# A change to a kernel

A Trainium2 kernel in Tile. Each change is traced through the code before it is run; then its result is given, and at the end why.

## The inputs

From the reference program:

~~~python
D_MODEL = 1024
BATCH = 1
SEQ = 256
DEPTH = 1
CHUNK = 64
MEM_LEN = 256
POOL_GROUPS = 4
POOL_WIDTH = 512
POOL_GROUP_DIM = POOL_WIDTH // POOL_GROUPS
POOL_WINDOWS = (2, 4, 8, 16)
CONV_WIDTH = 512
DW_WIDTH = 31
ATTN_HEADS = 4
ATTN_HEAD_DIM = 128
ATTN_WIDTH = ATTN_HEADS * ATTN_HEAD_DIM
N_BRANCH = 3
COL_POOL = POOL_WIDTH
COL_CONV = COL_POOL + 2 * CONV_WIDTH
COL_Q = COL_CONV + ATTN_WIDTH
IN_COLS = COL_Q + N_BRANCH * D_MODEL
N_EXPERTS = 32
TOP_K = 4
D_FF = D_MODEL
SWIGLU_LIMIT = 7.0
SWIGLU_ALPHA = 1.702
MOE_BLOCK = 256
LN_EPS = 1e-5
DEEPNORM_ALPHA = (2.0 * DEPTH) ** 0.25
DEEPNORM_BETA = (8.0 * DEPTH) ** -0.25
kernel_name = "hybrid_pool_conv_memattn_moe_deepnorm"
_first_inputs = setup_inputs
_narrow_inputs = setup_inputs
~~~

The reference program's inputs, by name, type and shape:

~~~text
x: float32 [1, 256, 1024]
mem: float32 [1, 256, 1024]
mem_ln_g: float32 [1024]
mem_ln_b: float32 [1024]
w_in: float32 [1, 1024, 5120]
b_in: float32 [1, 5120]
pool_w: float32 [1, 4, 128, 128]
pool_scale: float32 [1, 512]
pool_proj: float32 [1, 512, 1024]
conv_dw: float32 [1, 31, 512]
conv_dw_b: float32 [1, 512]
conv_ln_g: float32 [1, 512]
conv_ln_b: float32 [1, 512]
conv_pw: float32 [1, 512, 1024]
conv_pw_b: float32 [1, 1024]
w_kv: float32 [1, 1024, 1024]
attn_o: float32 [1, 512, 1024]
w_out: float32 [1, 1024, 1024]
b_out: float32 [1, 1024]
ln1_g: float32 [1, 1024]
ln1_b: float32 [1, 1024]
router_w: float32 [1, 1024, 32]
router_b: float32 [1, 32]
exp_up: float32 [1, 32, 1024, 2048]
exp_up_b: float32 [1, 32, 2048]
exp_down: float32 [1, 32, 1024, 1024]
exp_down_b: float32 [1, 32, 1024]
ln2_g: float32 [1, 1024]
ln2_b: float32 [1, 1024]
~~~

## The kernel

This version passes the check below.

~~~python
from contextlib import ExitStack
from itertools import islice
import concourse.bass as bass
import concourse.tile as tile
from concourse import mybir
from concourse._compat import with_exitstack
F32 = mybir.dt.float32
F32R = mybir.dt.float32r
BF = mybir.dt.bfloat16
I32 = mybir.dt.int32
U32 = mybir.dt.uint32
AF = mybir.ActivationFunctionType
OP = mybir.AluOpType
AX = mybir.AxisListType
D = 1024
T = 256
NT = T // 128
KT = D // 128
NE = 32
TOPK = 4
FF = 1024
SLOT = 2048
RING = 19
TAPS = 31
NF = 34
NCONT = 8
AHEAD = 3
CAP = 64
LATE = 9
RESID = 20
WARM = 10
MEMC = 3
SHARE = 896
EPS = 1e-5
ALPHA = 2.0 ** 0.25
LIMIT = 7.0
SWISH = 1.702
SCALE = 128 ** -0.5
V_BIN = 0
V_PSC = 40
V_DW = 44
V_DWB = V_DW + 4 * TAPS
V_CG = V_DWB + 4
V_CB = V_CG + 4
V_PWB = V_CB + 4
V_MG = V_PWB + 8
V_MB = V_MG + 8
V_L1G = V_MB + 8
V_L1B = V_L1G + 8
V_N = V_L1B + 8
@with_exitstack
def trunk(ctx: ExitStack, tc: tile.TileContext, A, out):
    nc = tc.nc
    ctx.enter_context(tc.manual_schedule())
    fix = ctx.enter_context(tc.tile_pool(name="fix", bufs=1))
    ring = ctx.enter_context(tc.tile_pool(name="ring", bufs=1))
    wk = ctx.enter_context(tc.tile_pool(name="wk", bufs=1))
    pspool = ctx.enter_context(tc.tile_pool(name="ps", bufs=1, space=bass.MemoryType.PSUM))
    banks = [0, 0, 8]
    def bank(shape=(128, 512)):
        banks[0] += 1
        banks[1] += 1
        return pspool.tile(list(shape), F32, name=f"bank{banks[1]}", tag=f"b{banks[0] % banks[2]}")
    free = list(range(RING))
    counter = [0]
    def take(slot, dt=F32):
        counter[0] += 1
        if isinstance(slot, str):
            return wk.tile([128, SLOT], dt, name=f"r{counter[0]}", tag=slot)
        return ring.tile([128, SLOT], dt, name=f"r{counter[0]}", tag=f"r{slot}")
    spare = {"X": 24, "Y": NF + 12 * NE, "A": NF + KT, "D": NF}
    idle = ["X"]
    stash = []
    wanted = [0]
    def release(slot):
        if isinstance(slot, str):
            idle.append(slot)
        elif wanted[0]:
            wanted[0] -= 1
            stash.append(slot)
        else:
            free.append(slot)
    plan = []
    wf = A["w_front"]
    for i in range(NF):
        plan.append(("f", i))
    for e in range(NE + 1):
        if e < NE:
            for k in range(KT):
                plan.append(("u", e, k))
        if e > 0:
            for k in range(4):
                plan.append(("d", e - 1, k))
    loaded = {}
    pos = [0]
    def fetch(key, slot):
        t = take(slot)
        if key == ("f", 1):
            for h in range(2):
                nc.sync.dma_start(t[:, h * 1024:(h + 1) * 1024], wf[1][:, h * 1024:(h + 1) * 1024])
        elif key[0] == "f":
            nc.sync.dma_start(t, wf[key[1]])
        elif key[0] == "u":
            nc.sync.dma_start(t, A["exp_up"][key[1], key[2] * 128:(key[2] + 1) * 128, :])
        else:
            nc.sync.dma_start(
                t.rearrange("p (k n) -> p k n", k=2),
                A["exp_down"][key[1], key[2] * 256:(key[2] + 1) * 256, :].rearrange("(k p) n -> p k n", p=128))
        return t, slot
    def pump(end=len(plan)):
        while pos[0] < end:
            fit = [t for t in idle if pos[0] < spare[t]]
            if fit:
                idle.remove(fit[0])
            elif not free:
                return
            key = plan[pos[0]]
            loaded[key] = fetch(key, fit[0] if fit else free.pop(0))
            pos[0] += 1
    def lend(name):
        idle.append(name)
        pump()
    def weight(key):
        if key not in loaded:
            pump()
        return loaded[key][0]
    def done(key):
        release(loaded.pop(key)[1])
        pump()
    held = [free.pop() for _ in range(NCONT + 2 * AHEAD)]
    cont = {}
    def hold(name, dt=F32):
        slot = held.pop(0)
        cont[name] = slot
        return take(slot, dt)
    def drop(*names):
        for n in names:
            held.append(cont.pop(n))
    def give(*names):
        for n in names:
            free.append(cont.pop(n))
        pump()
    parts_slots = [(held.pop(), held.pop()) for _ in range(AHEAD)]
    parts = {}
    def cut(hi, lo, src, eng=None):
        nc.scalar.copy(hi, src)
        (eng or nc.vector).tensor_sub(lo, src, hi.bitcast(F32))
    nextp = [1]
    def prep():
        i = nextp[0]
        nextp[0] += 1
        raw = weight(("f", i))
        hs, ls = parts_slots[i % AHEAD]
        h, l = take(hs, F32R), take(ls, F32R)
        if i == 1:
            for n in range(2):
                sl = slice(n * 1024, (n + 1) * 1024)
                cut(h[:, sl], l[:, sl], raw[:, sl])
        else:
            nc.scalar.copy(h, raw)
            for eng, sl in ((nc.vector, slice(0, SHARE)), (nc.gpsimd, slice(SHARE, SLOT))):
                eng.tensor_sub(l[:, sl], raw[:, sl], h[:, sl].bitcast(F32))
        parts[i] = (h, l)
        done(("f", i))
    def part(i, k):
        while nextp[0] < min(i + AHEAD, NF):
            prep()
        h, l = parts.pop(i)
        return h.rearrange("p (k n) -> p k n", k=k), l.rearrange("p (k n) -> p k n", k=k)
    def mm3(ps, a, b, first, last):
        nc.tensor.matmul(ps, a[0], b[0], start=first, stop=False)
        nc.tensor.matmul(ps, a[0], b[1], start=False, stop=False)
        nc.tensor.matmul(ps, a[1], b[0], start=False, stop=last)
    xraw = hold("xT")
    xT = xraw.rearrange("p (k t) -> p k t", k=KT)
    w0 = hold("w0")
    HALF = SLOT // 2
    seed = fix.tile([128, 1], F32, name="seed")
    nc.vector.memset(seed, 0.0)
    nc.scalar.activation(seed, seed, AF.Sigmoid)
    xsrc = A["xT"].rearrange("p k t -> p (k t)")
    for h in range(4):
        sl = slice(h * HALF // 2, (h + 1) * HALF // 2)
        nc.sync.dma_start(w0[:, sl], wf[0][:, sl])
        nc.scalar.dma_start(xraw[:, sl], xsrc[:, sl])
    pos[0] = 1
    pump(3)
    vec = fix.tile([128, V_N], F32, name="vec")
    nc.scalar.dma_start(vec, A["vec"])
    mem = wk.tile([128, NT, D], F32, name="mem", tag="Y")
    nc.sync.dma_start(mem, A["mem"].rearrange("(b p) d -> p b d", p=128))
    pump()
    rw = fix.tile([128, KT, NE], F32, name="rw")
    nc.sync.dma_start(rw, A["router_w"].rearrange("(k p) e -> p k e", p=128))
    rb = fix.tile([128, NE], F32, name="rb")
    nc.sync.dma_start(rb, bass.AP(tensor=A["router_b"].tensor, offset=A["router_b"].offset, ap=[[0, 128], [1, NE]]))
    cons = fix.tile([128, 128 + NE], F32, name="cons")
    nc.sync.dma_start(cons, A["cons"])
    ratio = fix.tile([128, 4, 16], F32, name="ratio")
    nc.sync.dma_start(ratio, A["ratio"])
    ident = fix.tile([128, 128], F32, name="ident")
    nc.scalar.dma_start(ident, A["ident"])
    tri = fix.tile([128, 128], BF, name="tri")
    ones = fix.tile([128, 128], BF, name="ones")
    sel = fix.tile([96, NE], BF, name="sel")
    onesm = fix.tile([128, 128], F32, name="onesm")
    iota_i = wk.tile([128, 4, CAP], I32, name="iota_i", tag="B")
    iota = fix.tile([128, 4, CAP], F32, name="iota")
    iota_e = fix.tile([128, NE], F32, name="iota_e")
    nc.vector.memset(onesm, 1.0 / 512)
    def warm(n):
        ps = bank()
        for _ in range(n):
            nc.tensor.matmul(ps[:, 0:128], onesm, onesm, start=True, stop=True)
    warm(WARM)
    nc.gpsimd.iota(iota_i, pattern=[[CAP, 4], [1, CAP]], base=1, channel_multiplier=0)
    nc.gpsimd.tensor_copy(iota, iota_i)
    nc.gpsimd.memset(ones, 1.0)
    nc.gpsimd.tensor_scalar(iota_e, iota[:, 0, 0:NE], -1.0, None, op0=OP.add)
    def vcol(i):
        return vec[:, i:i + 1]
    def rsqrt_steps(y, v, t):
        nc.vector.tensor_scalar(t.bitcast(I32), v.bitcast(I32), 1, None, op0=OP.logical_shift_right)
        yield
        nc.vector.tensor_scalar(y.bitcast(I32), t.bitcast(I32), -1.0, float(0x5F3759DF), op0=OP.mult, op1=OP.add)
        yield
        for _ in range(3):
            nc.vector.tensor_mul(t, y, y)
            yield
            nc.vector.scalar_tensor_tensor(t, t, -0.5, v, op0=OP.mult, op1=OP.mult)
            yield
            nc.vector.scalar_tensor_tensor(y, t, 1.5, y, op0=OP.add, op1=OP.mult)
            yield
    def rsqrt_col(y, v, t):
        h, q = t[:, 0:1], t[:, 1:2]
        nc.vector.tensor_scalar(q.bitcast(I32), v.bitcast(I32), 1, None, op0=OP.logical_shift_right)
        yield
        nc.vector.tensor_scalar(h, v, -0.5, None, op0=OP.mult)
        nc.vector.tensor_scalar(y.bitcast(I32), q.bitcast(I32), -1.0, float(0x5F3759DF), op0=OP.mult, op1=OP.add)
        yield
        for _ in range(3):
            nc.vector.scalar_tensor_tensor(q, y, h, y, op0=OP.mult, op1=OP.mult)
            yield
            nc.vector.scalar_tensor_tensor(y, q, 1.5, y, op0=OP.add, op1=OP.mult)
            yield
    def both(*gens):
        gens = list(gens)
        while gens:
            gens = [g for g in gens if next(g, "end") != "end"]
    def norm_tiles(name):
        return [wk.tile([128, NT] + dims, F32, name=name + str(i)) for i, dims in enumerate(([2, 6], [2], [5]))]
    def row_norm(b, st, mv, r1):
        nc.vector.bn_aggr(mv[:, b, :], st[:, b])
        yield
        nc.vector.tensor_scalar(r1[:, b, 0:1], mv[:, b, 1:2], EPS, None, op0=OP.add)
        yield
        yield from rsqrt_col(r1[:, b, 1:2], r1[:, b, 0:1], r1[:, b, 2:4])
        nc.vector.scalar_tensor_tensor(r1[:, b, 4:5], mv[:, b, 0:1], -1.0, r1[:, b, 1:2], op0=OP.mult, op1=OP.mult)
    xh = hold("xh", F32R)
    xl = hold("xl", F32R)
    c1 = hold("h")
    hpad = c1[:, :4 * 286].rearrange("p (c t) -> p c t", c=4)
    sgs = c1[:, 1144:1144 + 512].rearrange("p (c t) -> p c t", c=2)
    nc.vector.memset(hpad[:, :, 0:30], 0.0)
    c2 = hold("acc")
    acc = c2[:, :1024].rearrange("p (c t) -> p c t", c=4)
    sq = c2[:, 1024:].rearrange("p (c t) -> p c t", c=4)
    for h in range(4):
        sl = slice(h * HALF // 2, (h + 1) * HALF // 2)
        cut(xh[:, sl], xl[:, sl], xraw[:, sl])
    xs = (xh.rearrange("p (k t) -> p k t", k=KT), xl.rearrange("p (k t) -> p k t", k=KT))
    def pick(p, k, sl):
        return p[0][:, k, sl], p[1][:, k, sl]
    EV = slice(0, T)
    def cols_unit(i, act_parts, nk=KT, n=2):
        w = part(i, nk)
        out_ = []
        for j in range(0, n, 2):
            ps = bank((128, 2, T))
            for c in range(2):
                for k in range(nk):
                    mm3(ps[:, c, :], pick(w, k, slice((j + c) * 128, (j + c + 1) * 128)), pick(act_parts, k, EV),
                        k == 0, k == nk - 1)
            out_.append(ps)
        return out_
    def taps():
        for cs in ((0, 1), (2, 3)):
            for j in range(TAPS):
                for c in cs:
                    src = hpad[:, c, j:j + T]
                    w = vcol(V_DW + c * TAPS + j)
                    if j == 0:
                        nc.vector.tensor_scalar(acc[:, c, :], src, w, vcol(V_DWB + c), op0=OP.mult, op1=OP.add)
                    else:
                        nc.vector.scalar_tensor_tensor(acc[:, c, :], src, w, acc[:, c, :], op0=OP.mult, op1=OP.add)
                    yield
    conv_steps = taps()
    def conv(n):
        for _ in range(n):
            if next(conv_steps, "end") == "end":
                return
    for c in range(4):
        if c == 0:
            prep()
            w = w0.rearrange("p (k n) -> p k n", k=KT)
            ps = [bank((128, 2, T)) for _ in range(2)]
            for k in range(KT):
                for j in range(2):
                    nc.tensor.matmul(ps[j][:, 0, :], w[:, k, j * 128:(j + 1) * 128], xT[:, k, :], start=k == 0,
                                     stop=k == KT - 1)
            pa, pg = ps[0][:, 0, :], ps[1][:, 0, :]
            prep()
        else:
            ps, = cols_unit(c, xs)
            pa, pg = ps[:, 0, :], ps[:, 1, :]
        if c == MEMC:
            tiles = norm_tiles("m")
            for b in range(NT):
                for n in range(2):
                    nc.vector.bn_stats(tiles[0][:, b, n, :], mem[:, b, n * 512:(n + 1) * 512])
            both(row_norm(0, *tiles), row_norm(1, *tiles), islice(conv_steps, 8))
            for b in range(NT):
                nc.vector.tensor_scalar(mem[:, b, :], mem[:, b, :], tiles[1][:, b, 0:1], tiles[2][:, b, 1:2],
                                        op0=OP.subtract, op1=OP.mult)
        sg = sgs[:, c % 2, :]
        nc.scalar.activation(sg, pg, AF.Sigmoid, bias=vcol(V_BIN + 8 + c))
        nc.vector.scalar_tensor_tensor(hpad[:, c, 30:286], pa, vcol(V_BIN + 4 + c), sg, op0=OP.add,
                                       op1=OP.mult)
        if c > 0:
            conv(8 if c < 3 else 0)
    drop("xT", "w0")
    u = hold("u")[:, :1088].rearrange("p (g t) -> p g t", g=4)
    nc.vector.memset(u[:, :, 0:16], 0.0)
    for i in range(2):
        ps, = cols_unit(4 + i, xs)
        for c in range(2):
            g = 2 * i + c
            nc.scalar.activation(u[:, g, 16:272], ps[:, c, :], AF.Identity, bias=vcol(V_BIN + g))
        conv(6 if i else 2)
    pw = wk.tile([128, 4, 128], F32, name="pw", tag="A")
    nc.gpsimd.dma_start(pw, A["pool_w"].rearrange("g c d -> c g d"))
    mraw = wk.tile([128, SLOT], F32, name="memT", tag="D")
    memT = mraw.rearrange("p (k m) -> p k m", k=KT)
    mh, ml = hold("mh", F32R), hold("ml", F32R)
    for i in range(4):
        ps = bank((128, 2, T))
        for c in range(2):
            k = 2 * i + c
            for b in range(NT):
                nc.tensor.transpose(ps[:, c, b * 128:(b + 1) * 128], mem[:, b, k * 128:(k + 1) * 128], ident)
        for c in range(2):
            k = 2 * i + c
            nc.scalar.activation(memT[:, k, :], ps[:, c, :], AF.Identity, bias=vcol(V_MB + k), scale=vcol(V_MG + k))
        cut(mh[:, i * 512:(i + 1) * 512], ml[:, i * 512:(i + 1) * 512], mraw[:, i * 512:(i + 1) * 512])
    ms = (mh.rearrange("p (k m) -> p k m", k=KT), ml.rearrange("p (k m) -> p k m", k=KT))
    lend("Y")
    sums = wk.tile([128, SLOT], F32, name="sums", tag="D")
    sa = sums[:, :1088].rearrange("p (g t) -> p g t", g=4)
    sb = sums[:, 1088:1904].rearrange("p (g t) -> p g t", g=3)
    c7 = hold("qk")
    qT = c7[:, :1024].rearrange("p (h t) -> p h t", h=4)
    kT = c7[:, 1024:].rearrange("p (h t) -> p h t", h=4)
    for i in range(2):
        ps, = cols_unit(6 + i, xs)
        for c in range(2):
            h = 2 * i + c
            nc.scalar.activation(qT[:, h, :], ps[:, c, :], AF.Identity, bias=vcol(V_BIN + 12 + h))
        if i == 0:
            src = u
            for l in range(1, 5):
                g0 = l - 1
                s0 = 2 ** l if l < 4 else 16
                st = 2 ** (l - 1)
                dst = sa[:, g0:] if l % 2 else sb[:, l - 2:]
                src = src[:, 1:] if l > 1 else src
                nc.vector.tensor_add(dst[:, :, s0:272], src[:, :, s0:272], src[:, :, s0 - st:272 - st])
                src = dst
            for g in range(4):
                win = sa[:, g] if g % 2 == 0 else sb[:, g - 1]
                nc.vector.tensor_mul(win[:, 16:32], win[:, 16:32], ratio[:, g, :])
                nc.vector.scalar_tensor_tensor(u[:, g, 16:272], win[:, 16:272], 0.5 ** (g + 1), u[:, g, 16:272],
                                               op0=OP.mult, op1=OP.subtract)
        else:
            conv(6)
    def y_parts(src, name):
        t = hold(name, F32R)
        cut(t[:, :1024], t[:, 1024:], src)
        return t[:, :1024].rearrange("p (k t) -> p k t", k=4), t[:, 1024:].rearrange("p (k t) -> p k t", k=4)
    for i in range(2):
        ps, = cols_unit(8 + i, ms)
        nc.scalar.copy(kT[:, 2 * i:2 * i + 2, :], ps)
        conv(8)
    for i in range(2):
        ps = bank((128, 2, T))
        for c in range(2):
            g = 2 * i + c
            nc.tensor.matmul(ps[:, c, :], pw[:, g, :], u[:, g, 16:272], start=True, stop=True)
        for c in range(2):
            g = 2 * i + c
            nc.scalar.mul(sq[:, g, :], ps[:, c, :], vcol(V_PSC + g))
    drop("u")
    c8 = hold("v")
    v = c8[:, :1024].rearrange("p (b n) -> p b n", b=2)
    yattn = c8[:, 1024:].rearrange("p (h t) -> p h t", h=4)
    for i in range(2):
        w = part(10 + i, KT)
        ps = bank((128, 2, T))
        for b in range(2):
            for k in range(KT):
                mm3(ps[:, b, :], pick(ms, k, slice(b * 128, (b + 1) * 128)), pick(w, k, EV), k == 0, k == KT - 1)
        nc.scalar.copy(v[:, :, i * 256:(i + 1) * 256], ps)
        conv(8)
    drop("mh", "ml")
    yps = y_parts(c2[:, 1024:], "yp")
    ps = bank()
    for k in range(KT):
        nc.tensor.matmul(ps[:, 0:NE], vcol(V_L1B + k).to_broadcast([128, 128]), rw[:, k, :], start=k == 0,
                         stop=k == KT - 1)
    nc.vector.tensor_add(rb, ps[:, 0:NE], rb)
    conv(0)
    for k in range(KT):
        nc.gpsimd.tensor_scalar(rw[:, k, :], rw[:, k, :], vcol(V_L1G + k), 0.0, op0=OP.mult, op1=OP.add)
    mxs = wk.tile([128, 4, 2, 2], F32, name="mxs")
    prob = hold("prob").rearrange("p (h b m) -> p h b m", h=4, b=2)
    for h in range(4):
        ps = bank((128, 2, T))
        for b in range(NT):
            nc.tensor.matmul(ps[:, b, :], qT[:, h, b * 128:(b + 1) * 128], kT[:, h, :], start=True, stop=True)
        mx = mxs[:, h]
        nc.vector.tensor_reduce(mx[:, 0, :], ps, axis=AX.X, op=OP.max)
        nc.vector.tensor_scalar(mx[:, 0, :], mx[:, 0, :], -SCALE, None, op0=OP.mult)
        for b in range(NT):
            nc.scalar.activation(prob[:, h, b, :], ps[:, b, :], AF.Exp, bias=mx[:, 0, b:b + 1], scale=SCALE,
                                 accum_out=mx[:, 1, b:b + 1])
    nc.vector.reciprocal(mxs[:, :, 1, :], mxs[:, :, 1, :])
    for h in range(4):
        for b in range(NT):
            nc.vector.tensor_scalar(prob[:, h, b, :], prob[:, h, b, :], mxs[:, h, 1, b:b + 1], None, op0=OP.mult)
    drop("qk")
    conv(4)
    nc.gpsimd.tensor_copy(tri, cons[:, 0:128])
    nc.gpsimd.tensor_copy(sel, cons[:96, 128:])
    ebias = fix.tile([96, 3 * FF], BF, name="ebias")
    ebc = wk.tile([128, SLOT], F32, name="ebc", tag="D")
    eraw = ebc[:, 0:512]
    eres = ebc[:, 512:1024]
    eparts = ebc[:, 1024:1792].bitcast(BF).rearrange("p (s n) -> p s n", s=3)
    def bias_parts(n, q0):
        p = n * NE
        nc.gpsimd.dma_start(eraw[:p], A["ebias"][q0 * NE:(q0 + n) * NE])
        yield
        nc.gpsimd.tensor_copy(eparts[:p, 0], eraw[:p])
        nc.gpsimd.tensor_sub(eres[:p], eraw[:p], eparts[:p, 0])
        nc.gpsimd.tensor_copy(eparts[:p, 1], eres[:p])
        nc.gpsimd.tensor_sub(eraw[:p], eres[:p], eparts[:p, 1])
        nc.gpsimd.tensor_copy(eparts[:p, 2], eraw[:p])
        for s in range(3):
            for q in range(n):
                nc.sync.dma_start(ebias[s * NE:(s + 1) * NE, (q0 + q) * 512:(q0 + q + 1) * 512],
                                    eparts[q * NE:(q + 1) * NE, s])
    csn = fix.tile([128, NE], F32, name="csn")
    ps = bank()
    for k in range(KT):
        nc.tensor.matmul(ps[:, 0:NE], onesm, rw[:, k, :], start=k == 0, stop=k == KT - 1)
    nc.vector.tensor_scalar(csn, ps[:, 0:NE], -512.0, None, op0=OP.mult)
    def gates(base, idx, tile_, steps):
        for i in range(4):
            ps, = cols_unit(idx + i, xs)
            for c in range(2):
                m = 2 * i + c
                nc.scalar.activation(tile_[:, m, :], ps[:, c, :], AF.Sigmoid, bias=vcol(V_BIN + base + m))
            conv(steps)
    merged_raw = hold("merged")
    merged = merged_raw.rearrange("p (k t) -> p k t", k=KT)
    def project(idx, y, gate, first, bias, then=None):
        for j in range(2):
            for i, ps in enumerate(cols_unit(idx + j, y, 4, 4)):
                m0 = 4 * j + 2 * i
                mm = slice(m0, m0 + 2)
                if bias:
                    for c in range(2):
                        nc.vector.scalar_tensor_tensor(gate[:, m0 + c, :], ps[:, c, :], vcol(V_PWB + m0 + c),
                                                       gate[:, m0 + c, :], op0=OP.add, op1=OP.mult)
                else:
                    nc.vector.tensor_mul(gate[:, mm, :], ps, gate[:, mm, :])
                if not first:
                    nc.vector.tensor_add(merged[:, mm, :], merged[:, mm, :], gate[:, mm, :])
            if then:
                then(j)
    bp = bias_parts(4, 0)
    next(bp)
    gates(16, 12, merged, 9)
    next(bp, None)
    bp = bias_parts(2, 4)
    next(bp)
    project(16, yps, merged, True, False)
    next(bp, None)
    drop("yp")
    pTs = wk.tile([128, 2, 2, T], F32, name="pTs", tag="A")
    def prob_t(h):
        ps = bank((128, 2, T))
        for m in range(2):
            for b in range(NT):
                nc.tensor.transpose(ps[:, m, b * 128:(b + 1) * 128], prob[:, h, b, m * 128:(m + 1) * 128], ident)
        nc.scalar.copy(pTs[:, h % 2], ps)
    prob_t(0)
    for h in range(4):
        if h < 3:
            prob_t(h + 1)
        ps = bank((128, 2, T))
        for m in range(2):
            nc.tensor.matmul(ps[:, 0, :], v[:, m, h * 128:(h + 1) * 128], pTs[:, h % 2, m, :], start=m == 0,
                             stop=m == 1)
        nc.vector.tensor_copy(yattn[:, h, :], ps[:, 0, :])
    yas = y_parts(c8[:, 1024:], "ya")
    drop("prob")
    give("v")
    lend("A")
    lend("D")
    ga = hold("g1").rearrange("p (k t) -> p k t", k=KT)
    gates(32, 18, ga, 9)
    conv(200)
    x1 = wk.tile([128, NT, D], F32, name="x1", tag="X")
    nc.gpsimd.dma_start(x1, A["x"].rearrange("(b p) d -> p b d", p=128))
    bout = wk.tile([128, D], F32, name="bout", tag="B")
    nc.gpsimd.dma_start(bout, bass.AP(tensor=A["rows1"].tensor, offset=A["rows1"].offset, ap=[[0, 128], [1, D]]))
    pm = bank((128, 2, T))
    for c in range(4):
        nc.tensor.matmul(pm[:, 0, :], onesm, acc[:, c, :], start=c == 0, stop=c == 3)
    for c in range(4):
        nc.vector.tensor_sub(acc[:, c, :], acc[:, c, :], pm[:, 0, :])
        nc.scalar.activation(sq[:, c, :], acc[:, c, :], AF.Square)
    project(22, yas, ga, False, False)
    drop("ya")
    give("g1")
    var = c1[:, 0:T]
    rstd = c1[:, T:2 * T]
    scr = c1[:, 2 * T:3 * T]
    ycs = []
    def norm_steps():
        ps = bank((128, 2, T))
        for c in range(4):
            nc.tensor.matmul(ps[:, 0, :], onesm, sq[:, c, :], start=c == 0, stop=c == 3)
        nc.vector.tensor_scalar(var, ps[:, 0, :], EPS, None, op0=OP.add)
        yield
        yield from rsqrt_steps(rstd, var, scr)
        yield
        for c in range(4):
            nc.vector.tensor_mul(acc[:, c, :], acc[:, c, :], rstd)
            yield
        for c in range(4):
            nc.scalar.activation(sq[:, c, :], acc[:, c, :], AF.Sigmoid, bias=vcol(V_CB + c), scale=vcol(V_CG + c))
            nc.vector.tensor_scalar(acc[:, c, :], acc[:, c, :], vcol(V_CG + c), vcol(V_CB + c), op0=OP.mult,
                                    op1=OP.add)
            yield
        for c in range(4):
            nc.vector.tensor_mul(acc[:, c, :], acc[:, c, :], sq[:, c, :])
            yield
        drop("h")
        ycs.extend(y_parts(c2[:, :1024], "yc"))
    conv_steps = norm_steps()
    gc = hold("g2").rearrange("p (k t) -> p k t", k=KT)
    gates(24, 24, gc, 10)
    conv(200)
    drop("xh", "xl")
    give("acc")
    gh_, gl_ = hold("gh", F32R), hold("gl", F32R)
    def merged_parts(j):
        for i in (2 * j, 2 * j + 1):
            sl = slice(i * 512, (i + 1) * 512)
            cut(gh_[:, sl], gl_[:, sl], merged_raw[:, sl])
    project(28, ycs, gc, False, True, merged_parts)
    drop("yc", "g2")
    for b in range(NT):
        for n in range(2):
            half = x1[:, b, n * 512:(n + 1) * 512]
            nc.vector.scalar_tensor_tensor(half, half, ALPHA, bout[:, n * 512:(n + 1) * 512], op0=OP.mult,
                                           op1=OP.add)
    give("merged")
    gs = (gh_.rearrange("p (k t) -> p k t", k=KT), gl_.rearrange("p (k t) -> p k t", k=KT))
    free.extend(held)
    held.clear()
    pump()
    lt = wk.tile([128, NT, 128], F32, name="lt", tag="B")
    x1T = wk.tile([128, KT, T], F32, name="x1T", tag="D")
    rt = fix.tile([128, 528], F32, name="rt")
    lg = rt[:, 0:64].rearrange("p (b e) -> p b e", b=2)
    slot = rt[:, 64:128].rearrange("p (b e) -> p b e", b=2)
    gate = rt[:, 128:192].rearrange("p (b e) -> p b e", b=2)
    hot = rt[:, 192:448].rearrange("p (b k e) -> p b k e", b=2, k=TOPK)
    top = rt[:, 448:464].rearrange("p (b k) -> p b k", b=2)
    idx = rt[:, 464:480].bitcast(U32).rearrange("p (b k) -> p b k", b=2)
    w4 = rt[:, 480:488].rearrange("p (b k) -> p b k", b=2)
    sm = rt[:, 488:490]
    ng = rt[:, 490:492]
    over = rt[0:1, 492:492 + NE]
    most = rt[0:1, 524:525]
    maskb = fix.tile([128, 2, NE], BF, name="maskb")
    po = [[bank() for _ in range(2)] for _ in range(NT)]
    def w_out(w, i, b, n):
        for k in range(2):
            mm3(po[b][n], pick(gs, 2 * i + k, slice(b * 128, (b + 1) * 128)),
                pick(w, k, slice(n * 512, (n + 1) * 512)), i == 0 and k == 0, i == 3 and k == 1)
    st, mv, r1 = norm_tiles("n")
    def residual(b, n):
        half = x1[:, b, n * 512:(n + 1) * 512]
        nc.vector.tensor_add(half, po[b][n], half)
        nc.vector.bn_stats(st[:, b, n, :], half)
    def turn(b, i):
        ps = bank((128, 4, 128))
        for k in range(4):
            nc.tensor.transpose(ps[:, k, :], x1[:, b, (4 * i + k) * 128:(4 * i + k + 1) * 128], ident)
        nc.scalar.copy(x1T[:, 4 * i:4 * i + 4, b * 128:(b + 1) * 128], ps)
    def off_mean(b, ps):
        nc.vector.scalar_tensor_tensor(lg[:, b, :], csn, mv[:, b, 0:1], ps[:, 0:NE], op0=OP.mult, op1=OP.add)
    def normed(b):
        for n in range(2):
            half = x1[:, b, n * 512:(n + 1) * 512]
            nc.scalar.activation(half, half, AF.Identity, bias=r1[:, b, 4:5], scale=r1[:, b, 1:2])
    def logits(b):
        ps = bank()
        for k in range(KT):
            g = k % 4
            nc.tensor.matmul(ps[g * NE:(g + 1) * NE, 0:128], rw[:, k, :], x1T[:, k, b * 128:(b + 1) * 128],
                             start=k < 4, stop=k >= 4)
        nc.scalar.copy(lt[:, b, :], ps[:, 0:128])
        ps = bank()
        nc.tensor.matmul(ps[:, 0:NE], lt[:, b, :], cons[:, 128:], start=True, stop=True)
        return ps
    def chosen(b):
        nc.vector.scalar_tensor_tensor(lg[:, b, :], lg[:, b, :], r1[:, b, 1:2], rb, op0=OP.mult, op1=OP.add)
        yield
        nc.vector.max(top[:, b, :], lg[:, b, :])
        yield
        nc.vector.max_index(idx[:, b, :], top[:, b, :], lg[:, b, :])
        yield
        nc.vector.tensor_tensor(hot[:, b], iota_e[:, None, :].to_broadcast([128, TOPK, NE]),
                                idx[:, b, 0:TOPK, None].to_broadcast([128, TOPK, NE]), op=OP.is_equal)
        yield
        with nc.allow_low_precision(reason="at most one of the four terms is 1, the others are 0"):
            nc.vector.tensor_reduce(maskb[:, b, :], hot[:, b].rearrange("p k e -> p e k"), axis=AX.X, op=OP.add)
    for i in range(2):
        w = part(30 + i, 2)
        for b in range(NT):
            for n in range(2):
                w_out(w, i, b, n)
    ws = [part(32, 2), part(33, 2)]
    for b in range(NT):
        for n in range(2):
            for i in range(2):
                w_out(ws[i], 2 + i, b, n)
            residual(b, n)
            if (b, n) == (0, 1):
                both(row_norm(0, st, mv, r1))
            if (b, n) == (1, 0):
                for i in range(2):
                    turn(0, i)
    give("gh", "gl")
    for hs, ls in parts_slots:
        free.extend((hs, ls))
    pump()
    turn(1, 0)
    ps0 = logits(0)
    turn(1, 1)
    ps1 = logits(1)
    norm1 = row_norm(1, st, mv, r1)
    for _ in range(4):
        next(norm1)
    off_mean(0, ps0)
    both(norm1, chosen(0))
    off_mean(1, ps1)
    for b in range(NT):
        normed(b)
    ps = bank()
    nc.tensor.matmul(ps[:, 0:32], tri, maskb[:, 0, :], start=True, stop=True)
    both(chosen(1))
    nc.tensor.matmul(ps[:, 32:64], ones, maskb[:, 0, :], start=True, stop=False)
    nc.tensor.matmul(ps[:, 32:64], tri, maskb[:, 1, :], start=False, stop=True)
    nc.tensor.matmul(ps[:, 64:96], ones, maskb[:, 0, :], start=True, stop=False)
    nc.tensor.matmul(ps[:, 64:96], ones, maskb[:, 1, :], start=False, stop=True)
    nc.vector.scalar_tensor_tensor(slot, ps[:, 0:64].rearrange("p (b e) -> p b e", b=2), 1.0, maskb, op0=OP.add,
                                   op1=OP.mult)
    cnt = fix.tile([1, NE + 1], I32, name="cnt")
    ps_r = ps
    def late_router():
        nc.vector.tensor_scalar(ng, top[:, :, 0], -1.0, None, op0=OP.mult)
        for b in range(NT):
            nc.scalar.activation(w4[:, b, :], top[:, b, 0:TOPK], AF.Exp, bias=ng[:, b:b + 1],
                                 accum_out=sm[:, b:b + 1])
        nc.vector.reciprocal(sm, sm)
        for b in range(NT):
            nc.vector.tensor_scalar(w4[:, b, :], w4[:, b, :], sm[:, b:b + 1], None, op0=OP.mult)
            nc.vector.tensor_tensor(hot[:, b], hot[:, b], w4[:, b, :, None].to_broadcast([128, TOPK, NE]), op=OP.mult)
            nc.vector.tensor_reduce(gate[:, b, :], hot[:, b].rearrange("p k e -> p e k"), axis=AX.X, op=OP.add)
    def residual_rows():
        slots = [stash.pop() for _ in range(2)]
        gb1, t = (take(i).rearrange("p (r d) -> p r d", r=2) for i in slots)
        nc.scalar.dma_start(t[0:1], A["rows1"][:, 1:3])
        for r in range(2):
            nc.gpsimd.partition_broadcast(gb1[:, r, :], t[0:1, r, :], channels=128)
        nc.gpsimd.tensor_scalar(gb1, gb1, ALPHA, 0.0, op0=OP.mult, op1=OP.add)
        for b in range(NT):
            nc.gpsimd.tensor_mul(t[:, b, :], x1[:, b, :], gb1[:, 0, :])
            nc.gpsimd.tensor_add(t[:, b, :], t[:, b, :], gb1[:, 1, :])
        yield
        for b in range(NT):
            for h in range(2):
                nc.tensor.matmul(z[b][h], ident, t[:, b, h * 512:(h + 1) * 512], start=False, stop=False)
        free.extend(slots)
        pump()
    gd = wk.tile([128, SLOT], F32, name="gd", tag="A")
    gl = gd[:, :1024].rearrange("p (i n) -> p i n", i=2)
    dsb = gd[:, 1024:]
    xg = wk.tile([128, KT, 2, CAP], F32, name="xg", tag="B")
    wd_ = wk.tile([128, SLOT], F32, name="wd_", tag="D")
    sg = wd_[:, 0:512]
    act = wd_[:, 512:1024]
    actT = wd_[:, 1024:1536].rearrange("p (c j) -> p c j", c=4)
    gt = wd_[:, 1536:1792]
    gh = wd_[:, 1792:].rearrange("p (b s j) -> p b s j", b=2, s=2)
    actTos = [fix.tile([128, 4, 128], F32, name=f"actTo{i}") for i in range(2)]
    oh = fix.tile([128, 2, 2, CAP], F32, name="oh")
    banks[2] = 4
    z = [[pspool.tile([128, 512], F32, name=f"z{b}{h}", tag=f"b{4 + 2 * b + h}") for h in range(2)]
         for b in range(NT)]
    def zero_sums():
        nc.gpsimd.memset(dsb[:, 0:256], 0.0)
        for b in range(NT):
            for h in range(2):
                nc.tensor.matmul(z[b][h], ones, dsb[:, 0:256].bitcast(BF), start=True, stop=False)
    def hots(e):
        io = iota[:, 0, None, :].to_broadcast([128, 2, CAP])
        for b in range(NT):
            nc.vector.tensor_tensor(oh[:, b], io, slot[:, b, e:e + 2, None].to_broadcast([128, 2, CAP]),
                                    op=OP.is_equal)
    def gated(e):
        io = iota[:, 0, None, :].to_broadcast([128, 2, CAP])
        for b in range(NT):
            for s in range(2):
                nc.vector.tensor_scalar(gh[:, b, s], iota[:, 0], slot[:, b, e + s:e + s + 1],
                                        gate[:, b, e + s:e + s + 1], op0=OP.is_equal, op1=OP.mult)
    def rows_of(dst, ps, k):
        nc.scalar.activation(dst, ps, AF.Identity, bias=vcol(V_L1B + k), scale=vcol(V_L1G + k))
    def gather():
        for i in range(2):
            ps = bank((128, 4, 2 * CAP))
            for c in range(4):
                k = 4 * i + c
                for b in range(NT):
                    nc.tensor.matmul(ps[:, c, :], x1[:, b, k * 128:(k + 1) * 128], oh[:, b], start=b == 0,
                                     stop=b == 1)
            for c in range(4):
                rows_of(xg[:, 4 * i + c].rearrange("p s j -> p (s j)"), ps[:, c, :], 4 * i + c)
    def gate_t(dst):
        ps = bank()
        for b in range(NT):
            nc.tensor.transpose(ps[:, b * 128:(b + 1) * 128], gh[:, b], ident)
        nc.scalar.copy(dst, ps[:, 0:T])
    def up(e, rows, last=True):
        psg, psl = bank(), bank()
        bias = sel[:, e:e + 1].to_broadcast([96, CAP])
        outs = [(p[h * 64:h * 64 + 64], (2 * i + h) * 512) for i, p in enumerate((psg, psl)) for h in range(2)]
        for o, n in outs:
            nc.tensor.matmul(o, bias, ebias[:, n:n + 512], start=True, stop=False)
        for k in range(KT):
            w = weight(("u", e, k))
            for o, n in outs:
                nc.tensor.matmul(o, rows(k), w[:, n:n + 512], start=False, stop=k == KT - 1)
            if last:
                done(("u", e, k))
        return psg, psl
    def swiglu(psg, psl):
        nc.vector.tensor_scalar(gl[:, 0], psg, LIMIT, None, op0=OP.min)
        nc.scalar.activation(sg, gl[:, 0], AF.Sigmoid, scale=SWISH)
        nc.vector.tensor_scalar(gl[:, 1], psl, LIMIT, -LIMIT, op0=OP.min, op1=OP.max)
        nc.vector.scalar_tensor_tensor(gl[:, 1], gl[:, 1], 1.0, gl[:, 0], op0=OP.add, op1=OP.mult)
        nc.vector.tensor_mul(act, gl[:, 1], sg)
    def act_t(actT):
        ps = bank((128, 4, 128))
        for c in range(4):
            nc.tensor.transpose(ps[:, c, :], act[:, c * 128:(c + 1) * 128], ident)
        nc.scalar.copy(actT, ps)
    def down(e, actT, last=True):
        psd = bank()
        bias = sel[:, e:e + 1].to_broadcast([96, CAP])
        for h in range(2):
            nc.tensor.matmul(psd[h * 64:h * 64 + 64], bias, ebias[:, 2048 + h * 512:2560 + h * 512], start=True,
                             stop=False)
        for k in range(KT):
            w = weight(("d", e, k // 2)).rearrange("p (k n) -> p k n", k=2)
            for h in range(2):
                nc.tensor.matmul(psd[h * 64:h * 64 + 64], actT[:, k % 4, (k // 4) * 64:(k // 4) * 64 + 64],
                                 w[:, k % 2, h * 512:(h + 1) * 512], start=False, stop=k == KT - 1)
            if last and k % 2:
                done(("d", e, k // 2))
        return psd
    def scatter(gt=gt, rows=dsb, stop=False):
        for b in range(NT):
            for h in range(2):
                nc.tensor.matmul(z[b][h], gt[:, b * 128:(b + 1) * 128], rows[:, h * 512:(h + 1) * 512], start=False,
                                 stop=stop)
    xo = sg.rearrange("p (k j) -> p k j", k=KT)
    def more_rows(e, blk, n):
        io = iota[:, blk, None, :].to_broadcast([128, 2, CAP])
        for b in range(NT):
            nc.vector.tensor_scalar(oh[:, b], io, slot[:, b, e:e + 1], None, op0=OP.is_equal)
        for i in range(2):
            ps = bank((128, 4, 2 * CAP))
            for c in range(4):
                k = 4 * i + c
                for b in range(NT):
                    nc.tensor.matmul(ps[:, c, :], x1[:, b, k * 128:(k + 1) * 128], oh[:, b], start=b == 0,
                                     stop=b == 1)
            for c in range(4):
                rows_of(xo[:, 4 * i + c, 0:n], ps[:, c, 0:n], 4 * i + c)
    def more_up(e, blk):
        more_rows(e, blk, CAP)
        ps2 = up(e, lambda k: xo[:, k, :], False)
        swiglu(*ps2)
        act_t(actTos[e % 2])
    def more_down(e, blk):
        for b in range(NT):
            nc.vector.tensor_scalar(gh[:, b], iota[:, blk, None, :].to_broadcast([128, 2, CAP]), slot[:, b, e:e + 1],
                                    gate[:, b, e:e + 1], op0=OP.is_equal, op1=OP.mult)
        go = gl[:, 1, 0:T]
        gate_t(go)
        psd = down(e, actTos[e % 2], False)
        nc.scalar.copy(gl[:, 0], psd)
        for b in range(NT):
            for h in range(2):
                nc.tensor.matmul(z[b][h], go[h * 64:h * 64 + 64, b * 128:(b + 1) * 128], gl[h * 64:h * 64 + 64, 0],
                                 start=False, stop=False)
    def few_up(e):
        more_rows(e, 1, 32)
        psu = bank()
        bias = sel[:, e:e + 1].to_broadcast([96, 32])
        for j in range(4):
            nc.tensor.matmul(psu[j * 32:j * 32 + 32], bias, ebias[:, j * 512:(j + 1) * 512], start=True, stop=False,
                             tile_position=(0, j * 32))
        for k in range(KT):
            w = weight(("u", e, k))
            for j in range(4):
                nc.tensor.matmul(psu[j * 32:j * 32 + 32], xo[:, k, 0:32], w[:, j * 512:(j + 1) * 512], start=False,
                                 stop=k == KT - 1, tile_position=(0, j * 32))
        g, l = gl[0:64, 0], gl[0:64, 1]
        nc.vector.tensor_scalar(g, psu[0:64], LIMIT, None, op0=OP.min)
        nc.scalar.activation(sg[0:64], g, AF.Sigmoid, scale=SWISH)
        nc.vector.tensor_scalar(l, psu[64:128], LIMIT, -LIMIT, op0=OP.min, op1=OP.max)
        nc.vector.scalar_tensor_tensor(l, l, 1.0, g, op0=OP.add, op1=OP.mult)
        nc.vector.tensor_mul(act[0:64], l, sg[0:64])
        ps = bank((128, 4, 64))
        for c in range(4):
            nc.tensor.transpose(ps[:, c, :], act[0:64, c * 128:(c + 1) * 128], ident[0:64, 0:64])
        nc.scalar.copy(actTos[e % 2][:, :, 0:64], ps)
    def few_down(e):
        gx = act.rearrange("p (n b q) -> p n b q", n=2, b=2)
        nc.vector.memset(act, 0.0)
        io = iota[:, 1, None, 0:32].to_broadcast([128, 2, 32])
        for h in range(2):
            for b in range(NT):
                nc.vector.tensor_scalar(gx[:, h, b].rearrange("p (i n j) -> p i n j", i=2, n=2)[:, :, h, :], io,
                                        slot[:, b, e:e + 1], gate[:, b, e:e + 1], op0=OP.is_equal, op1=OP.mult)
        ps = bank((128, 2, T))
        for h in range(2):
            for b in range(NT):
                nc.tensor.transpose(ps[:, h, b * 128:(b + 1) * 128], gx[:, h, b], ident)
        go = gl[:, 1].rearrange("p (h t) -> p h t", h=2)
        nc.scalar.copy(go, ps)
        psd = bank()
        bias = sel[:, e:e + 1].to_broadcast([96, 32])
        for h in range(2):
            nc.tensor.matmul(psd[h * 32:h * 32 + 32], bias, ebias[:, 2048 + h * 512:2560 + h * 512], start=True,
                             stop=False, tile_position=(0, h * 32))
        for c in range(4):
            for i in range(2):
                k = 4 * i + c
                w = weight(("d", e, k // 2)).rearrange("p (k n) -> p k n", k=2)
                for h in range(2):
                    q = (2 * i + h) * 32
                    nc.tensor.matmul(psd[q:q + 32], actTos[e % 2][:, c, i * 32:i * 32 + 32],
                                     w[:, k % 2, h * 512:(h + 1) * 512], start=i == 1 and c == 0, stop=c == 3,
                                     tile_position=(0, q))
        nc.scalar.copy(gl[:, 0], psd)
        for b in range(NT):
            for h in range(2):
                nc.tensor.matmul(z[b][h], go[:, h, b * 128:(b + 1) * 128], gl[:, 0], start=False, stop=False)
    def count(e):
        return nc.values_load(cnt[0:1, e:e + 1], min_val=0, max_val=T)
    def arms(n, many, few):
        with tc.If(n > CAP, preferred_fallthrough_block=False):
            at = banks[0]
            with tc.If(n > CAP + 32) as test:
                many()
            banks[0] = at
            with test.Else():
                few()
        banks[0] = at
    def extra_up(e):
        arms(ns[e], lambda: more_up(e, 1), lambda: few_up(e))
    def extra_down(e):
        if e > 0:
            arms(ns[e], lambda: more_down(e, 1), lambda: few_down(e))
    def base(e):
        return 2 * CAP if e else CAP
    def rest(e):
        n = count(e)
        with tc.If(n > base(e)):
            keys = [("u", e, k) for k in range(KT)] + [("d", e, k) for k in range(4)]
            kept = {key: loaded[key] for key in keys if key in loaded}
            for key in keys:
                if key not in kept:
                    loaded[key] = fetch(key, free.pop(0))
            def blocks(blk):
                more_up(e, blk)
                more_down(e, blk)
                if blk < 3:
                    with tc.If(n > (blk + 1) * CAP):
                        blocks(blk + 1)
            blocks(base(e) // CAP)
            for key in keys:
                if key not in kept:
                    free.append(loaded.pop(key)[1])
    def second(e):
        psd = down(e, actT)
        p = e % 2 * 64
        nc.scalar.copy(dsb[p:p + 64, 0:512], psd[0:64])
        (nc.vector.tensor_copy if e == NE - 1 else nc.scalar.copy)(dsb[p:p + 64, 512:], psd[64:])
    hots(0)
    gather()
    nc.vector.tensor_copy(cnt[:, 0:NE], ps_r[0:1, 64:96])
    nc.vector.tensor_scalar(over, ps_r[0:1, 64:96], -2.0 * CAP, 0.0, op0=OP.add, op1=OP.max)
    for e in (0, NE - 1):
        nc.vector.tensor_scalar(over[:, e:e + 1], ps_r[0:1, 64 + e:65 + e], -1.0 * CAP, 0.0, op0=OP.add, op1=OP.max)
    nc.vector.tensor_reduce(most, over, axis=AX.X, op=OP.max)
    nc.vector.tensor_copy(cnt[:, NE:NE + 1], most)
    late_router()
    ns = {}
    for e in range(NE):
        par = e % 2
        if e == NE - 1:
            r2 = take(free.pop(0))[0:1].rearrange("p (r d) -> p r d", r=2)
            nc.scalar.dma_start(r2, A["rows2"])
            gb = take(free.pop(0)).rearrange("p (r d) -> p r d", r=2)
            for r in range(2):
                nc.gpsimd.partition_broadcast(gb[:, r, :], r2[:, r, :], channels=128)
        if e > 0:
            ns[e] = count(e)
        if e == RESID:
            wanted[0] = 2
        if e == RESID + 1:
            resid = residual_rows()
            next(resid)
        if e == RESID + 2:
            next(resid, None)
        if 0 < e < LATE:
            extra_up(e)
        if par and e < NE - 1:
            hots(e + 1)
        ps2 = up(e, lambda k: xg[:, k, par, :], e < LATE)
        extra_down(e - 1)
        swiglu(*ps2)
        if par and e < NE - 1:
            gather()
        if e == 0:
            zero_sums()
        if par == 0:
            gated(e)
            if e == 0:
                gate_t(gt)
        if e > 0:
            second(e - 1)
        act_t(actT)
        if e >= LATE:
            extra_up(e)
            for k in range(KT):
                done(("u", e, k))
        if par == 0 and e > 0:
            scatter()
            gate_t(gt)
    with tc.If(nc.values_load(cnt[0:1, NE:NE + 1], min_val=0, max_val=T) > 0, preferred_fallthrough_block=False):
        extra_down(NE - 1)
        for e in range(NE):
            rest(e)
    second(NE - 1)
    scatter(stop=True)
    y = take(free.pop(0)).rearrange("p (b d) -> p b d", b=NT)
    st, mv, r1 = norm_tiles("l")
    def stats(b):
        for h in range(2):
            nc.vector.bn_stats(st[:, b, h, :], z[b][h])
            yield
    both(stats(0))
    both(row_norm(0, st, mv, r1), stats(1))
    for h in range(2):
        yh = y[:, 0, h * 512:(h + 1) * 512]
        nc.scalar.activation(yh, z[0][h], AF.Identity, bias=r1[:, 0, 4:5], scale=r1[:, 0, 1:2])
        nc.gpsimd.tensor_mul(yh, yh, gb[:, 0, h * 512:(h + 1) * 512])
        nc.gpsimd.tensor_add(yh, yh, gb[:, 1, h * 512:(h + 1) * 512])
        nc.scalar.dma_start(out[0:128, h * 512:(h + 1) * 512], yh)
    both(row_norm(1, st, mv, r1))
    for h in range(2):
        sl = slice(h * 512, (h + 1) * 512)
        yh = y[:, 1, sl]
        nc.vector.scalar_tensor_tensor(yh, z[1][h], mv[:, 1, 0:1], gb[:, 0, sl], op0=OP.subtract, op1=OP.mult)
        nc.vector.scalar_tensor_tensor(yh, yh, r1[:, 1, 1:2], gb[:, 1, sl], op0=OP.mult, op1=OP.add)
        nc.sync.dma_start(out[128:256, sl], yh)
def kernel(**inputs):
    import numpy as np
    import concourse.bacc as bacc
    from concourse.bass_utils import run_bass_kernel_spmd
    I = {k: np.asarray(v) for k, v in inputs.items()}
    w_in, w_kv = I["w_in"][0], I["w_kv"][0]
    def cols(w, *starts):
        w = np.concatenate([w[:, s:s + 128] for s in starts], axis=1)
        return w.reshape(KT, 128, 256).transpose(1, 0, 2).reshape(128, SLOT)
    def krows(w):
        return [w[i * 256:(i + 1) * 256].reshape(2, 128, D).transpose(1, 0, 2).reshape(128, SLOT)
                for i in range(w.shape[0] // 256)]
    def halves(w):
        return [w[:, i * 512:(i + 1) * 512].reshape(4, 128, 512).transpose(1, 0, 2).reshape(128, SLOT)
                for i in range(2)]
    def run_of(w, base, n):
        return [cols(w, base + 256 * i, base + 256 * i + 128) for i in range(n)]
    wf = [cols(w_in, 512 + 128 * c, 1024 + 128 * c) for c in range(4)]
    wf += run_of(w_in, 0, 2) + run_of(w_in, 1536, 2) + run_of(w_kv, 0, 4)
    wf += run_of(w_in, 2048, 4) + halves(I["pool_proj"][0])
    wf += run_of(w_in, 4096, 4) + halves(I["attn_o"][0])
    wf += run_of(w_in, 3072, 4) + halves(I["conv_pw"][0])
    wf += krows(I["w_out"][0])
    def per_part(v):
        return v.reshape(-1, 128).T
    dw = I["conv_dw"][0].reshape(TAPS, 4, 128).transpose(2, 1, 0).reshape(128, 4 * TAPS)
    vec = np.concatenate([per_part(I["b_in"][0]), per_part(I["pool_scale"][0]), dw, per_part(I["conv_dw_b"][0]),
                          per_part(I["conv_ln_g"][0]), per_part(I["conv_ln_b"][0]), per_part(I["conv_pw_b"][0]),
                          per_part(I["mem_ln_g"]), per_part(I["mem_ln_b"]),
                          per_part(I["ln1_g"][0]), per_part(I["ln1_b"][0])], axis=1)
    eb = np.concatenate([I["exp_up_b"][0], I["exp_down_b"][0]], axis=1)
    eye = np.eye(128, dtype=np.float32)
    cons = np.zeros((128, 128 + NE), np.float32)
    cons[:, :128] = np.triu(np.ones((128, 128), np.float32), 1)
    for s in range(4):
        cons[s * NE:(s + 1) * NE, 128:] = np.eye(NE, dtype=np.float32)
    ratio = np.ones((128, 4, 16), np.float32)
    for g in range(4):
        w = 2 ** (g + 1)
        for t in range(w):
            ratio[:, g, t] = w / min(t + 1, w)
    x = I["x"][0]
    ins = {
        "x": x, "xT": x.T.reshape(KT, 128, T).transpose(1, 0, 2), "mem": I["mem"][0], "w_front": np.stack(wf),
        "vec": vec, "pool_w": I["pool_w"][0],
        "rows1": np.stack([I["b_out"][0], I["ln1_g"][0], I["ln1_b"][0]])[None],
        "rows2": np.stack([I["ln2_g"][0], I["ln2_b"][0]])[None],
        "router_w": I["router_w"][0], "router_b": I["router_b"][0],
        "ebias": eb.reshape(NE, 6, 512).transpose(1, 0, 2).reshape(6 * NE, 512),
        "exp_up": I["exp_up"][0], "exp_down": I["exp_down"][0], "ident": eye, "cons": cons, "ratio": ratio,
    }
    nc = bacc.Bacc("TRN2", target_bir_lowering=False, num_devices=1)
    arrays, aps = {}, {}
    for name, a in ins.items():
        a = np.ascontiguousarray(a)
        arrays[f"in_{name}_dram"] = a
        aps[name] = nc.dram_tensor(f"in_{name}_dram", a.shape, mybir.dt.from_np(a.dtype), kind="ExternalInput").ap()
    out = nc.dram_tensor("out_0_dram", (T, D), F32, kind="ExternalOutput").ap()
    with tile.TileContext(nc) as tc:
        trunk(tc, aps, out)
    r = run_bass_kernel_spmd(nc, [arrays], core_ids=[0])
    return r.results[0]["out_0_dram"].reshape(1, T, D)
~~~

## The check

Each version is built for the chip and then run in the instruction-level simulator with its race detector on. The run must end, and the outputs must be finite and agree with the reference within bounds. A version can fail by a data race, a semaphore race, a deadlock, NaN or inf, wrong values, a read of memory that it has not written, or a refusal by the build. The simulator fills memory that was never written with NaN and refuses most reads of bytes that still belong to an earlier tile. Tile gives a tile its slot at its first write; tiles of one tag take their slots in the order in which the code first writes them, while other ready work may be reordered; a deadlock over slots is found when the kernel is built.

## Change 1, to the kernel above

~~~diff
--- before.py
+++ after.py
@@ -29,7 +29,7 @@
 LATE = 9
 RESID = 20
 WARM = 10
-MEMC = 3
+MEMC = 1
 SHARE = 896
 EPS = 1e-5
 ALPHA = 2.0 ** 0.25
@@ -327,7 +327,7 @@
         nc.vector.scalar_tensor_tensor(hpad[:, c, 30:286], pa, vcol(V_BIN + 4 + c), sg, op0=OP.add,
                                        op1=OP.mult)
         if c > 0:
-            conv(8 if c < 3 else 0)
+            conv((0 if c < 1 else 0) if c < 1 + 1 else 8)
     drop("xT", "w0")
     u = hold("u")[:, :1088].rearrange("p (g t) -> p g t", g=4)
     nc.vector.memset(u[:, :, 0:16], 0.0)
~~~

### Trace

1. The diff, hunk by hunk.
 - Hunk 1 sets `MEMC = 1`, so the block `if c == MEMC:` moves from trip 3 to trip 1 of `for c in range(4)`. It touches `mem` (tag Y), the `norm_tiles("m")` tiles, and, through `islice(conv_steps, 8)`, the tiles `hpad` and `acc`.
 - Hunk 2 replaces the tap counts by `conv((0 if c < 1 else 0) if c < 1 + 1 else 8)`, under `if c > 0`. It touches the same generator, `hpad` and `acc`. No shape, tag or semaphore call changes.

2. Tap counts. Before: c=1 gives 8, c=2 gives 8, c=3 gives 8 from `islice` and then 0, for 24 in total. After: c=1 gives 8 from `islice` and then 0, c=2 gives 8, c=3 gives 8, for 24 again. `taps()` has 2 × 31 × 2 = 124 steps, and its first 62 work on channels 0 and 1. Steps 0 to 23 are thus j = 0..11 on channels 0 and 1. The later `conv` calls see an unchanged position, so the totals agree.

3. Are the inputs of the moved mean and variance work ready at trip 1? `mem` is filled by `nc.sync.dma_start(mem, A["mem"]...)` before the loop. `vec` is loaded by `nc.scalar.dma_start(vec, A["vec"])`, also before it. `bn_stats` reads `mem[:, b, n * 512:(n + 1) * 512]` for b, n in {0, 1}, which that DMA covers. The first later readers of the normalised `mem` are the transposes after the loop. Tile derives the waits from these accesses. Closed for `mem`.

4. PSUM at trip 1: `ps, = cols_unit(c, xs)` takes one bank, and `pa`, `pg` are read after the block. The block calls no `bank()`, so the rotation over 8 tags is unchanged. The bank is merely held longer. Closed.

5. Who writes `hpad`? `nc.vector.memset(hpad[:, :, 0:30], 0.0)` covers columns 0 to 29 of all four channels. Columns 30 to 285 of channel c come only from `nc.vector.scalar_tensor_tensor(hpad[:, c, 30:286], pa, ...)`, which stands after the `if c == MEMC` block within trip c. In flat columns of the tile `h`, channel 1 occupies 286 to 571, of which 286 to 315 are zeroed; `sgs` starts at 1144 and does not overlap.

6. Does the moved generator read channel 1 before that write? At trip 1 the call is `both(row_norm(0, *tiles), row_norm(1, *tiles), islice(conv_steps, 8))`.
 - First round: `bn_aggr` for b=0, `bn_aggr` for b=1, then tap j=0, c=0. It reads `hpad[:, 0, 0:256]`; trip 0 wrote columns 30:286 and the memset the rest. Sound.
 - Second round: the two `tensor_scalar` additions, then tap j=0, c=1. `src = hpad[:, c, j:j + T]` is `hpad[:, 1, 0:256]`. Columns 0 to 29 are zero, and columns 30 to 255, 226 of them, have no write yet.
 - A middle trip, step 5, is j=2, c=1, reading columns 2 to 257. The last, step 7, is j=3, c=1, reading 3 to 258. All four channel-1 taps precede the write.

7. Could an earlier use of the slot have left bytes there? `held` begins as slots 18 down to 5, and `parts_slots` pops 5 to 10 from the end. `hold` then hands out 18 (`xT`), 17 (`w0`), 16 (`xh`), 15 (`xl`), 14 (`h`). Slot 14 has no earlier tile, because `free` retains only 0 to 4 for `fetch` at this stage. The bytes have never been written, so the simulator holds NaN there.

8. Could scheduling move the write ahead of the read? The read is traced first and the write second on the same bytes, so Tile records a write-after-read dependency that keeps the read first. Both are VectorE instructions, and the Trainium skill's PSUM page describes that engine's queue as strict FIFO. The order stands on every schedule.

9. In the passing version, `conv(8)` at trip 1 came after the `hpad[:, 1, 30:286]` write, and the block at trip 3 read channels 0 and 1 only, both written. That ordering is what the move removes. Should the read itself be let through, `acc[:, 1, :]` would be NaN and carry into `pm`, `merged` and the output.

10. Weighing: counts, banks and `mem` hold. The certain fault is the read of 226 unwritten columns of `hpad` channel 1 by the second tap, met early. NaN downstream is its consequence rather than a separate first failure. The forecast is a failure by reading memory never written.

Verdict before the run: it reads memory that it has not written, or goes out of bounds (chance of passing: 3 in 100).

### Result

The version read memory that it had not written, or went out of bounds.

~~~text
RuntimeError: Attempt to read data for sbuf tensor r11_134 (id: 31) accessed memory that's partially uninitialized
~~~

## Trying a fix

Step 6 found it: `r11` is the eleventh `take`, `hold("h")`, which backs `hpad`, and the second tap reads channel 1 unwritten. The repair must put trip 1's `hpad` write before the `MEMC` block, which keeps `MEMC = 1`, the interleaving and the tap counts.

~~~diff
--- before.py
+++ after.py
@@ -314,4 +314,8 @@
             ps, = cols_unit(c, xs)
             pa, pg = ps[:, 0, :], ps[:, 1, :]
+        sg = sgs[:, c % 2, :]
+        nc.scalar.activation(sg, pg, AF.Sigmoid, bias=vcol(V_BIN + 8 + c))
+        nc.vector.scalar_tensor_tensor(hpad[:, c, 30:286], pa, vcol(V_BIN + 4 + c), sg, op0=OP.add,
+                                       op1=OP.mult)
         if c == MEMC:
             tiles = norm_tiles("m")
@@ -323,8 +327,4 @@
                 nc.vector.tensor_scalar(mem[:, b, :], mem[:, b, :], tiles[1][:, b, 0:1], tiles[2][:, b, 1:2],
                                         op0=OP.subtract, op1=OP.mult)
-        sg = sgs[:, c % 2, :]
-        nc.scalar.activation(sg, pg, AF.Sigmoid, bias=vcol(V_BIN + 8 + c))
-        nc.vector.scalar_tensor_tensor(hpad[:, c, 30:286], pa, vcol(V_BIN + 4 + c), sg, op0=OP.add,
-                                       op1=OP.mult)
         if c > 0:
             conv((0 if c < 1 else 0) if c < 1 + 1 else 8)
~~~

Channels 0 and 1 are both fully written before the eight interleaved taps, which reach only column 258 of each. The 24 taps of the loop, the banks and the slots stay as counted. The moved statements share no tile with the `mem` normalisation, so Tile only has to order the `hpad` write before the taps. A second fault hidden behind the first, such as in the early use of `mem`, is possible but has no visible cause. Chance of passing: 95 in 100.

The patched version passed the check.

The pass confirms that writing trip 1's `hpad` columns first removes the refused read; the patched version was not run on a chip. It cures the fault. It gives up the place of the `mem` statistics ahead of that write in trip 1. "The repair must put" is too strong: by the code, dropping `islice` and calling `conv(8)` after the write would also do (not run), losing the interleaving.

## Why change 1 failed

A generator reads when it is advanced: every SBUF slice that a step of `taps()` reads must be written earlier in the traced program. This comes from the code of `taps()`; the refusal comes from the check. Before the change, the first `conv(8)` stood after trip 1's write, and the block ran on trip 3. A chip would be harmed too (not run): whatever bytes lie there fold into `acc[:, 1, :]`, and the later write does not redo those taps.

The trace in hindsight. The forecast was right. Step 6 decided it, by running `taps()` against trip 1; step 7 showed that no earlier tile had filled slot 14. Step 9 overstates: the taps j = 0 to 3 would put NaN in columns 27 to 255 of `acc[:, 1, :]`, since columns 0 to 26 read only the zeroed part of `hpad`. The results bear out the step 10 ranking: the check stopped at the read, before any NaN was reported, and the patched version passed with the steps 2 to 4 points on counts, `mem` and banks left standing. The NaN path in step 9 was not run.

To carry over. When a block that advances a shared generator is moved to an earlier loop trip, list what its next steps read and check that each slice is written before the step that reads it; an equal total of steps does not show that.
